# A change to a kernel

A Trainium2 kernel in Tile. Each change is traced through the code before it is run; then its result is given, and at the end why.

## The inputs

From the reference program:

~~~python
D_MODEL = 1024
BATCH = 1
SEQ = 256
DEPTH = 2
GRID_W = 64
CTX_LEN = 256
N_MIXERS = 2
N_HEADS = 16
N_KV_HEADS = 4
HEAD_DIM = D_MODEL // N_HEADS
GROUP = N_HEADS // N_KV_HEADS
Q_DIM = N_HEADS * HEAD_DIM
KV_DIM = N_KV_HEADS * HEAD_DIM
WINDOW = 128
BLOCK = 128
ROPE_THETA = 10000.0
ROPE_QUARTER = HEAD_DIM // 4
CONV_WIDTH = 3
D_FF = 2816
N_MOD = 9
RMS_EPS = 1e-6
NEG_INF = -1e30
HALF_STEP = 0.5
kernel_name = 'hybrid_shortconv_swa_macaron_dit'
_drawn_inputs = setup_inputs
def setup_inputs(seed: int = 0) -> dict:
    key = jax.random.key(seed)
    ks = jax.random.split(key, 16)
    n_conv = (DEPTH + 1) // N_MIXERS
    n_attn = DEPTH // N_MIXERS
    def w(k, shape, fan_in, gain=1.0):
        return gain * fan_in ** -0.5 * jax.random.normal(k, shape, jnp.float32)
    return {
        'x': jax.random.normal(ks[0], (BATCH, SEQ, D_MODEL), jnp.float32),
        'c': jax.random.normal(ks[1], (BATCH, D_MODEL), jnp.float32),
        'ctx': jax.random.normal(ks[2], (BATCH, CTX_LEN, D_MODEL), jnp.float32),
        'c_ctx': jax.random.normal(ks[3], (D_MODEL,), jnp.float32),
        'w_mod': w(ks[4], (DEPTH, D_MODEL, N_MOD * D_MODEL), D_MODEL, 0.5),
        'b_mod': 0.02 * jax.random.normal(ks[5], (DEPTH, N_MOD * D_MODEL), jnp.float32),
        'norm_g': 1.0 + 0.05 * jax.random.normal(ks[6], (DEPTH, 6, D_MODEL), jnp.float32),
        'ffn_w_gu': w(ks[7], (DEPTH, 2, D_MODEL, 2 * D_FF), D_MODEL),
        'ffn_w_down': w(ks[8], (DEPTH, 2, D_FF, D_MODEL), D_FF),
        'conv_w_in': w(ks[9], (n_conv, D_MODEL, 3 * D_MODEL), D_MODEL),
        'conv_w': w(ks[10], (n_conv, CONV_WIDTH, D_MODEL), CONV_WIDTH),
        'conv_w_out': w(ks[11], (n_conv, D_MODEL, D_MODEL), D_MODEL),
        'attn_w_qkv': w(ks[12], (n_attn, D_MODEL, Q_DIM + 2 * KV_DIM), D_MODEL),
        'attn_w_o': w(ks[13], (n_attn, Q_DIM, D_MODEL), Q_DIM),
        'attn_sink': 0.5 * jax.random.normal(ks[14], (n_attn, N_HEADS), jnp.float32),
    }
def setup_inputs(seed=0):
    import zlib
    import numpy as np
    out = dict(_drawn_inputs(seed))
    spreads = {}
    factors = {'attn_sink': 8.0}
    for name, (base, spread) in spreads.items():
        noise = np.random.default_rng([zlib.crc32(name.encode()), seed]).standard_normal(out[name].shape)
        drawn = base * np.exp(spread * noise) if base else spread * noise
        out[name] = __import__('jax').numpy.asarray(drawn.astype(out[name].dtype))
    for name, factor in factors.items():
        out[name] = (out[name] * factor).astype(out[name].dtype)
    return out
~~~

## The kernel

This version passes the check below. Parts that the changes do not touch are left out, as marked.

~~~python
from contextlib import ExitStack
import numpy as np
import concourse.bass as bass
import concourse.bacc as bacc
import concourse.tile as tile
from concourse import mybir
from concourse.bass_utils import run_bass_kernel_spmd
from concourse.masks import make_identity
F32 = mybir.dt.float32
F32R = mybir.dt.float32r
BF16 = mybir.dt.bfloat16
AF = mybir.ActivationFunctionType
ALU = mybir.AluOpType
AX = mybir.AxisListType
P = 128
D = 1024
KT = D // P
S = 256
N = 2 * S
DFF = 2816
FT = DFF // P
CHUNKS = {0: ((0, 7), (7, 14), (14, 22)), 2: ((0, 7), (7, 14), (14, 22)), 3: ((0, 7), (7, 14), (14, 22))}
HQ, HKV, HD = 16, 4, 64
GRID_W = 64
EPS = 1e-6
SLOT = 8
RING = 8
DOTS = [0, 3, 4, 5]
PAIRS = [1, 2, 6, 7]
ORDER = "ddwxzwdwdwswdwwsddwdss"
START = "c0 d000 d010 c1 d001 r0 d011 s0 r1 p0 s1 r2 p1 n04 d301 n06 n10 r3 n02 n00 n14 r4 d310 h0 t0 d400 r5 . d401 h1 d311 n12 d300 d411 h2 d410 . h3 r6 d500 r7 d510 h4 . t1 d501 d511 . n16 h5 h6 . h7 . . ."
RAW = 3
TAIL = [[[(0, 1), (2, 3), (4, 5), (6, 7)], [(0,), (1,), (2,), (3,), (4,), (5,), (6,), (7,)]], [[(0, 1), (2,), (3,), (4,), (5,), (6,), (7,)], [(0,), (1,), (2,), (3,), (4,), (5,), (6,), (7,)]], [[(0, 1), (2, 3), (4,), (5,), (6,), (7,)], [(0, 1), (2, 3), (4,), (5,), (6,), (7,)]], [[(0, 1), (2, 3), (4,), (5,), (6,), (7,)], [(0,), (1,), (2,), (3,), (4,), (5,), (6,), (7,)]]]
HEADS = [[[], []], [[(0, 1), (2,), (3,)], [(0,), (1,), (2,), (3,)]], [[(0, 1), (2,), (3,)], [(0,), (1,), (2,), (3,)]], [[], []]]
CONV_HEAD = 2
AT_TAIL = [(2.34, 3.97, 15.14, 16.36), (2.26, 3.97, 15.49, 17.43), (2.59, 3.6, 14.42, 17.25), (2.03, 2.96, 12.85, 16.35)]
AT_HEAD = [(2.1, 4.38, 12.64, 12.75), (3.64, 4.86, 13.86, 15.27), (3.45, 5.01, 14.82, 16.43), (1.54, 2.67, 12.39, 14.05)]
NMODS = (7, 6, 15)
PACE = 1
QUERIES = [(0, 1), (2, 3), (4,), (5,)]
LATE = 16
TURN = 3
SPARE = (0, 1, 0, 1, 0)
ATT = "s0 q6 s0 q7 x0 p s1 p s1 t00 x1 s2 r0 t01 t02 r1 s2 t03 v00 s3 v01 t10 t11 v02 s3 t12 v03 t13 v10 v11 t20 v12 s4 t21 v20 s4 v13 t22 t23 s5 t30 v21 s5 t31 v22 v30 v23 t32 t33 s6 t40 v31 s6 t41 v40 v32 o000 o001 t42 v41 v33 t43 o002 s7 t50 t51 o003 v50 v42 v43 s7 t52 t60 o010 v51 t53 t61 v52 v60 o011 t62 v53 t70 v61 t71 v62 t72 v70 t63 o012 v71 v63 t73 o013 v72 v73 o100 o101 o102 o103"
EXPT = 1
SCALE = "VAAG"
POOL = {0, 256, 2, 3, 1, 259, 260, 263, 264, 147, 148, 155, 156, 163, 165, 169, 170, 173, 176, 177, 178, 179, 54, 56, 58, 60, 61, 64, 68, 71, 72, 78, 91, 92, 94, 95, 223, 97, 99, 230, 103, 104, 233, 106, 235, 108, 236, 240, 114, 243, 245, 246, 247, 248, 249, 255}
X = slice(0, S)
Z = slice(S, N)
ALL = slice(0, N)
MODS = [(0, 1, 1), (0, 0, 1), (0, 2, 1), (0, 4, 1), (0, 3, 1), (0, 5, 1), (0, 7, 1), (0, 6, 1), (0, 8, 1),
        (1, 1, 1), (1, 0, 1), (1, 2, 1), (1, 4, 1), (1, 3, 1), (1, 5, 0), (1, 7, 0), (1, 6, 0), (1, 8, 0)]
def q_perm():
    heads = []
    for t in range(8):
        p, j = divmod(t, 4)
        heads += [8 * p + j, 8 * p + 4 + j]
    return np.concatenate([np.arange(h * HD, (h + 1) * HD) for h in heads])
def tiles_of(w):
    k, m = w.shape
    return w.reshape(k // P, P, m // P, P).transpose(2, 0, 1, 3)
def slots_of(seq):
    n = seq.shape[0]
    return seq.reshape(n // SLOT, SLOT, P, P).transpose(0, 2, 1, 3).reshape(n // SLOT, P, SLOT * P)
def halves_of(w):
    k = w.shape[0] // P
    return w.reshape(k // 2, 2, P, 2, 512).transpose(3, 0, 2, 1, 4).reshape(k, P, D)
def ffn_slots(w_gu, w_down, chunks):
    gu = tiles_of(w_gu)
    dn = tiles_of(w_down)
    out = []
    for a, b in chunks:
        out.append(slots_of(np.stack([gu[a:b], gu[FT + a:FT + b]], 1).reshape(-1, P, P)))
        out.append(slots_of(dn[:, a:b].reshape(-1, P, P)))
    return out
def lay_out(i):
    f = np.float32
    w = []
    w += ffn_slots(i["ffn_w_gu"][0, 0], i["ffn_w_down"][0, 0], CHUNKS[0])
    w[0][:4] = slots_of(w[0][:4].reshape(4, P, KT, P).transpose(2, 0, 1, 3).reshape(-1, P, P))
    ci = tiles_of(i["conv_w_in"][0]).reshape(3, 8, KT, P, P)
    w.append(slots_of(ci[[1, 2, 0]].transpose(1, 0, 2, 3, 4).reshape(-1, P, P)))
    w.append(slots_of(tiles_of(i["conv_w_out"][0]).reshape(-1, P, P)))
    w += ffn_slots(i["ffn_w_gu"][0, 1], i["ffn_w_down"][0, 1], CHUNKS[2])
    w += ffn_slots(i["ffn_w_gu"][1, 0], i["ffn_w_down"][1, 0], CHUNKS[3])
    qkv = i["attn_w_qkv"][0]
    pm = q_perm()
    q = slots_of(tiles_of(qkv[:, pm]).reshape(-1, P, P))
    v = qkv[:, D + 256:].reshape(2, 4, P, 256).transpose(0, 2, 1, 3).reshape(2, P, 1024)
    w += [q[:6], slots_of(tiles_of(qkv[:, D:D + 256]).reshape(-1, P, P)), v, q[6:]]
    w.append(halves_of(i["attn_w_o"][0][pm]))
    gu = tiles_of(i["ffn_w_gu"][1, 1]).reshape(2, FT, KT, P, P)
    w.append(slots_of(gu.transpose(1, 0, 2, 3, 4).reshape(-1, P, P)))
    w.append(halves_of(i["ffn_w_down"][1, 1]))
    wst = np.concatenate(w, 0)
    wm = i["w_mod"].reshape(2, D, 9, D).transpose(0, 2, 3, 1)
    wm = np.stack([wm[l, c] for l, c, _ in MODS]).reshape(len(MODS), KT, P, D)
    front = wm[:2].copy()
    wm[0] = front[:, DOTS].transpose(1, 0, 2, 3).reshape(KT, P, D)
    wide = front[:, PAIRS].reshape(2, 2, 2, P, KT, P).transpose(1, 4, 5, 0, 2, 3).reshape(2, 4, 2, P, 512)
    wm[1] = wide.transpose(0, 1, 3, 2, 4).reshape(KT, P, D)
    bm = i["b_mod"].reshape(2, 9, KT, P)
    bm = np.stack([bm[l, c] for l, c, _ in MODS]).transpose(2, 0, 1)
    ng = i["norm_g"].reshape(12, KT, P).transpose(2, 0, 1)
    cw = i["conv_w"][0].reshape(3, KT, P).transpose(2, 0, 1)
    xz = np.concatenate([i["x"][0], i["ctx"][0]], 0).reshape(N, KT, P).transpose(2, 1, 0)
    d = np.arange(HD)
    axis, half, quar = d // 32, (d // 16) % 2, d % 16
    tok = np.arange(S)
    inv = f(10000.0) ** (-(np.arange(16, dtype=f)) / f(16))
    pos = np.stack([(tok // GRID_W).astype(f), (tok % GRID_W).astype(f)])
    ang = pos[axis] * inv[quar][:, None]
    cos = np.tile(np.cos(ang), (2, 1)).astype(f)
    sin = np.tile(np.sin(ang), (2, 1)).astype(f)
    rot = np.zeros((P, P), f)
    for o in range(P):
        if half[o % HD] == 0:
            rot[o + 16, o] = -1.0
        else:
            rot[o - 16, o] = 1.0
    a = np.arange(P)
    m0 = np.where(a[None, :] <= a[:, None], 0.0, -1e30).astype(f)
    m1 = np.where(a[:, None] <= a[None, :], 0.0, -1e30).astype(f)
    cst = np.concatenate([cos, sin, cos * f(HD ** -0.5), sin * f(HD ** -0.5), rot, m0, m1], 1)
    cc = np.stack([i["c"].reshape(D), i["c_ctx"].reshape(D)])
    cp = cc.reshape(2, KT, P).transpose(2, 1, 0)
    vec = np.concatenate([cp.reshape(P, -1), bm.reshape(P, -1), ng.reshape(P, -1), cw.reshape(P, -1)], 1)
    arrays = dict(xz=xz, wst=wst, wmd=wm.reshape(-1, P, D), vec=vec, cst=cst, cc=cc.reshape(1, 2 * D),
                  snk=i["attn_sink"].reshape(1, HQ))
    return {k: np.ascontiguousarray(a) for k, a in arrays.items()}
CUTS = [(0, slice(0, 512)), (1, slice(0, 512)), (1, slice(0, S)), (1, slice(S, 512))]
class Kernel:
    def __init__(self, ctx, tc, a):
# ... lines 134 to 136 left out
        self.cp = ent(tc.tile_pool(name="cp", bufs=1))
        self.ring = ent(tc.tile_pool(name="ring", bufs=RING))
        self.wk = ent(tc.tile_pool(name="wk", bufs=2))
        self.ps = ent(tc.tile_pool(name="ps", bufs=4, space=bass.MemoryType.PSUM))
        self.st = ent(tc.tile_pool(name="st", bufs=2, space=bass.MemoryType.PSUM))
        self.ut = ent(tc.tile_pool(name="ut", bufs=2, space=bass.MemoryType.PSUM))
        self.slot_at = 0
        self.slots = {}
# ... lines 145 to 149 left out
        cp = self.cp
        crow = []
        for v in range(2):
            t = self.ring.tile([1, D], F32, name="crow", tag="raw", bufs=RAW)
# ... lines 154 to 156 left out
        self.vec = cp.tile([P, nvec], F32, name="vec")
# ... lines 158 to 163 left out
        self.xra = cp.tile([P, KT, N], F32, name="xr")
        self.xr = [self.xra[:, k] for k in range(KT)]
        self.one = cp.tile([P, 1], F32, name="one")
        nc.gpsimd.memset(self.one, 1.0)
        self.mean = cp.tile([P, 1], F32, name="mean")
        nc.gpsimd.memset(self.mean, 1.0 / D)
        self.mhalf = cp.tile([P, 2], F32, name="mhalf")
        nc.gpsimd.memset(self.mhalf, -0.5)
        self.ident = cp.tile([P, P], F32, name="ident")
        make_identity(nc, self.ident)
        self.sp = cp.tile([P, KT, 2], F32, name="sp")
        nc.scalar.activation(self.sp.rearrange("p k v -> p (k v)"), self.vec[:, 0:n0], AF.Silu)
        self.sc = [cp.tile([P, D], F32, name=f"sc{v}", tag=f"sc{v}") for v in range(2)]
        self.crow = crow
    def silu_rows(self, v):
        nc = self.nc
        for q in range(2):
            b = self.bank()
            nc.tensor.matmul(b, self.one[0:1, :].to_broadcast([1, P]), self.crow[v][:, q * 512:(q + 1) * 512], start=True, stop=True)
            nc.scalar.activation(self.sc[v][:, q * 512:(q + 1) * 512], b, AF.Silu)
    def load(self):
# ... lines 185 to 187 left out
        raw = self.ring.tile([P, SLOT * P], F32, name="raw", **(dict(tag="wmd", bufs=2) if spare else dict(tag="raw", bufs=RAW)))
        sub = nc.gpsimd if s in POOL else nc.vector
# ... lines 190 to 192 left out
        hi = self.ring.tile([P, SLOT * P], F32R, name="whi", tag="whi")
        lo = self.ring.tile([P, SLOT * P], F32R, name="wlo", tag="wlo")
        nc.scalar.activation(hi, raw, AF.Copy)
        d = sub.tensor_tensor(lo, raw, hi.bitcast(F32), ALU.subtract)
        if s in self.late:
            self.keep(d)
        return hi, lo
    def wslot(self, s):
        if s not in self.slots:
            assert s == self.slot_at, (s, self.slot_at)
            self.slots = {q: v for q, v in self.slots.items() if q > s - 12}
            self.slots[s] = self.load()
        return self.slots[s]
    def wtile(self, base, i):
        if base == 0 and i < 4 * KT:
            i = i % KT * 4 + i // KT
        s, j = divmod(i, SLOT)
        hi, lo = self.wslot(base + s)
        return hi[:, j * P:(j + 1) * P], lo[:, j * P:(j + 1) * P]
    def mod_fetch(self):
        m, j = divmod(self.mod_at, KT)
        self.mod_at += 1
        wt = self.ring.tile([P, D], F32, name="wmd", tag="wmd", bufs=2)
        self.nc.sync.dma_start(out=wt, in_=self.a["wmd"][m * KT + j])
        self.mod_due = (m, j, wt)
    def mod_step(self, last=False):
# ... lines 219 to 227 left out
        if j == 0:
            self.mods[l, c] = [self.cp.tile([P, KT], F32, name=f"mod{l}_{c}_{v}") for v in range(1 + both)]
# ... lines 230 to 239 left out
    def dot(self, wt, v, b, out):
        junk = self.wk.tile([P, D], BF16, name="junk", tag="junk", bufs=1)
        self.keep(self.nc.vector.tensor_tensor_reduce(junk, wt, self.sc[v], 1.0, b, ALU.mult, ALU.add, out))
    def keep(self, inst):
        self.tc.stamp_issue_order_token(inst.ins, "kept")
    def mods_until(self, n):
        while self.mod_at < n * KT:
            self.mod_step()
        if self.mod_due is not None:
            self.mod_step(True)
    def rms_of(self, parts, keep=lambda i: i):
        nc = self.nc
        prb = self.st.tile([P, 512], F32, name="prb", tag="st")
        pst = prb[:, S:S + 2]
        last = len(parts) - 1
# ... lines 255 to 257 left out
        ms = self.wk.tile([P, 2], F32, name="ms", tag="ms")
        keep(nc.vector.tensor_scalar(ms, pst, EPS, None, ALU.add))
        r = self.wk.tile([P, 2], F32, name="rr", tag="rr")
        nc.gpsimd.tensor_tensor(r, ms, self.mhalf, ALU.pow)
        return prb, r
    def spread(self, prb, r):
        for t in range(2):
            self.nc.tensor.transpose(prb[:, t * P:(t + 1) * P], r[:, t:t + 1].to_broadcast([P, P]), self.ident)
        return prb[:, :S]
    def half_bank(self):
        return self.ut.tile([P, 512], F32, name="ut", tag="ut")[:, :S]
    def new_h(self):
        self.h = [(self.cp.tile([P, N], F32R, name=f"hh{k}", tag=f"hh{k}"),
                   self.cp.tile([P, N], F32R, name=f"hl{k}", tag=f"hl{k}")) for k in range(KT)]
    def norms(self, v, y, parts, nxt):
        nc = self.nc
        sl = (X, Z)[v]
        pr = self.rms_of(parts)
# ... lines 276 to 278 left out
        for k in range(0, KT, 2):
            u = self.ut.tile([P, 512], F32, name="ut", tag="ut").rearrange("p (a s) -> p a s", a=2)
# ... lines 281 to 283 left out
            if k == 0:
                acc = sq = self.wk.tile([P, 2, S], F32, name="acc", tag="junk", bufs=1)
            else:
                sq = self.wk.tile([P, 2, S], F32, name="sq", tag="sq")
# ... lines 288 to 293 left out
        pr = self.rms_of([acc[:, 0]])
# ... lines 295 to 305 left out
    @staticmethod
    def weave(works, chain=None, at=()):
        at, t = list(at), 0.0
        for w in works:
            for us in w:
                t += us
                while at and t >= at[0]:
                    at.pop(0)
                    next(chain, None)
        for _ in chain or ():
            pass
    def groups(self, jobs, sl, rhs, base):
        nc = self.nc
        n = sl.stop - sl.start
        last = len(rhs) - 1
        for i, (rhi, rlo) in enumerate(rhs):
            for pt, w in jobs:
                whi, wlo = self.wtile(base, w + i)
                nc.tensor.matmul(pt[:, :n], whi, rhi[:, sl], start=i == 0, stop=False)
                nc.tensor.matmul(pt[:, :n], wlo, rhi[:, sl], start=False, stop=False)
                nc.tensor.matmul(pt[:, :n], whi, rlo[:, sl], start=False, stop=i == last)
            yield 3 * len(jobs) * n / 2350
    def bank(self):
        return self.ps.tile([P, 512], F32, name="mm", tag="mm")
    def hilo(self, pair, sl, src, sub=None, keep=False):
        hi, lo = pair
        self.nc.scalar.activation(hi[:, sl], src, AF.Copy)
        i = (sub or self.nc.vector).tensor_tensor(lo[:, sl], src, hi[:, sl].bitcast(F32), ALU.subtract)
        if keep:
            self.keep(i)
    def new_act(self, n):
        return [(self.cp.tile([P, N], F32R, name=f"ah{k}", tag=f"ah{k}"),
                 self.cp.tile([P, N], F32R, name=f"al{k}", tag=f"al{k}")) for k in range(n)]
    def new_y(self):
        return self.cp.tile([P, KT, N], F32, name="y", tag="y")
    def gate_up(self, sl, base, ms, act):
        nc = self.nc
        n = sl.stop - sl.start
        banks = [self.bank() for _ in range(2 * len(ms))]
        tiles = [(2 * m + q) * KT for m in ms for q in range(2)]
        if len(ms) == 1 and sl is ALL:
            for b, w in zip(banks, tiles):
                yield from self.groups([(b, w)], sl, self.h, base)
        else:
            for w in tiles:
                self.wtile(base, w)
            yield from self.groups(list(zip(banks, tiles)), sl, self.h, base)
        for i, m in enumerate(ms):
            pg, pu = banks[2 * i:2 * i + 2]
            sg = self.wk.tile([P, N], F32, name="sg", tag="tmp", bufs=3)
            nc.scalar.activation(sg[:, :n], pg[:, :n], AF.Silu)
            pr = self.wk.tile([P, N], F32, name="pr", tag="tmp", bufs=3)
            self.keep(nc.vector.tensor_mul(pr[:, :n], pu[:, :n], sg[:, :n]))
            self.hilo(act[m], sl, pr[:, :n], keep=True)
    def project(self, sl, base, ms, nk, act, y, part, fin=None):
        banks = [self.bank() for _ in ms]
        assert len(act) == nk
        for m in ms:
            self.wtile(base, m * nk + nk - 1)
        yield from self.groups([(p, m * nk) for p, m in zip(banks, ms)], sl, act, base)
        for p, m in zip(banks, ms):
            self.projected(sl, p, m, y, part, fin)
    def projected(self, sl, p, m, y, part, fin):
# ... lines 369 to 375 left out
        if part in ("last", "only"):
            parts, coef = fin
            if m == 0:
                parts.append(self.wk.tile([P, S], F32, name="accy", tag="accy0" if sl is X else "accy1", bufs=1))
                sq = parts[0]
            else:
                sq = self.wk.tile([P, S], F32, name="sqy", tag="sqy")
# ... lines 383 to 385 left out
            nc.scalar.activation(ym, ym, AF.Copy, scale=coef[:, m:m + 1])
    def tail(self, l, j, base, nk, act, y, part, nxt):
        coef = self.mods[l, 3 * j + 2]
        parts = [[], []]
        self.new_h()
        works = [[self.project(sl, base, ms, nk, act, y, part, (parts[v], coef[v])) for ms in TAIL[3 * l + j][v]]
                 for v, sl in enumerate((X, Z))]
        self.weave(works[0])
        self.weave(works[1], self.norms(0, y, parts[0], nxt), AT_TAIL[3 * l + j])
        return self.norms(1, y, parts[1], nxt)
    def pacer(self, nmods, njobs):
        todo = nmods * KT - self.mod_at
        state = [0, 0]
        def pace(weight=1):
            state[0] += weight
            while state[1] < min(todo, -(-todo * state[0] // njobs)):
                self.mod_step()
                state[1] += 1
        return pace
    def ffn(self, l, j, nxt, nmods, pending):
        base = self.slot_at if pending else 0
        m0 = sum(map(len, HEADS[3 * l + j - 1][0])) if pending else 2
        pace = self.pacer(nmods, PACE * (22 - m0) + 16)
        for ci, (a, b) in enumerate(CHUNKS[3 * l + j]):
            nk = b - a
            if ci == 0 and not pending:
                start = self.start()
                next(start)
            act = self.new_act(nk)
            if ci > 0:
                m0 = 0
            elif pending:
                self.weave([self.gate_up(X, base, ms, act) for ms in HEADS[3 * l + j - 1][0]], pending, AT_HEAD[3 * l + j - 1])
                self.weave([self.gate_up(Z, base, ms, act) for ms in HEADS[3 * l + j - 1][1]])
            else:
                for _ in self.gate_up(ALL, base, range(m0), act):
                    next(start, None)
            for m in range(m0, nk):
                self.weave([self.gate_up(ALL, base, [m], act)])
                pace(PACE)
            base += 2 * nk
            y = y if ci else self.new_y()
            part = ("first", "mid", "last")[ci]
            if ci < 2:
                for m in range(KT):
# ... lines 431 to 437 left out
    def row(self, coef, q, out):
        pt = self.st.tile([P, 512], F32, name="rt", tag="st")
        for j in range(4):
            k = 4 * q + j
            self.nc.tensor.transpose(pt[:, j * P:(j + 1) * P], coef[:, k:k + 1].to_broadcast([P, P]), self.ident)
        self.nc.scalar.activation(out, pt.rearrange("p (a s) -> p a s", a=2), AF.Copy)
    def token_major(self, b):
        self.xt[b] = [self.cp.tile([P, 512], F32, name="xt", tag=f"hh{4 + 2 * b + n}") for n in range(2)]
        for n in range(2):
            pt = self.st.tile([P, 512], F32, name="xp", tag="st")
            for j in range(4):
                self.nc.tensor.transpose(pt[:, j * P:(j + 1) * P], self.xr[4 * n + j][:, b * P:(b + 1) * P], self.ident)
            self.nc.vector.tensor_copy(self.xt[b][n], pt)
    def mean_square(self, src, ss, n):
        junk = self.wk.tile([P, 512], F32, name="sqt", tag="junk", bufs=1)
        self.nc.scalar.activation(junk[:, :src.shape[1]], src, AF.Square, scale=D ** -0.5, accum_out=ss[:, n:n + 1])
    def inv_rms(self, ss, keep=lambda i: i):
        ms = self.wk.tile([P, 1], F32, name="ms", tag="ms")
        keep(self.nc.vector.scalar_tensor_tensor(ms, ss[:, 0:1], EPS, ss[:, 1:2], ALU.add, ALU.add))
        if ss.shape[1] == 3:
            keep(self.nc.vector.tensor_add(ms, ms, ss[:, 2:3]))
        r = self.wk.tile([P, 1], F32, name="rr", tag="rr")
        self.nc.gpsimd.tensor_tensor(r, ms, self.mhalf[:, 0:1], ALU.pow)
        return r
    def part_of(self, n, bank, row, ss, y, keep=lambda i: i):
        self.mean_square(bank, ss, n)
        r = self.inv_rms(ss, keep) if n == 1 else None
        keep(self.nc.vector.tensor_mul(y.rearrange("p (a s) -> p a s", a=2), bank.rearrange("p (a s) -> p a s", a=2), row[n]))
        return r
    def last_part(self, product, banks, row, ss, y, keep=lambda i: i):
        for q in range(2):
            c = slice(q * S, (q + 1) * S)
            bank = banks[q][:, :S]
            product(bank, c)
            self.mean_square(bank, ss, 1 + q)
            if q == 1:
                r = self.inv_rms(ss, keep)
            keep(self.nc.vector.tensor_mul(y[:, c], bank, row[1][:, q]))
        return r
    def conv(self, l, nxt, nmods, pending):
        nc = self.nc
        base = self.slot_at
        act = self.new_act(KT)
        y = self.new_y()
        pace = self.pacer(nmods, KT - CONV_HEAD)
        def mix(sl, m, cg, u, b):
            n = sl.stop - sl.start
            nh = n // S
            cs = self.wk.tile([P, N], F32, name="sg", tag="tmp", bufs=3)
            nc.scalar.activation(cs[:, :n], cg[:, :n], AF.Copy)
            cu = self.wk.tile([P, nh, S + 2], F32, name="cu", tag="sq" if nh == 2 else "sqy")
            nc.vector.memset(cu[:, :, 0:S + 2:S + 1], 0.0)
            v3 = lambda t: t[:, :n].rearrange("p (h s) -> p h s", h=nh)
            nc.vector.tensor_mul(cu[:, :, 1:S + 1], v3(u), v3(cs))
            t = self.wk.tile([P, N], F32, name="pr", tag="tmp", bufs=3)
            nc.scalar.activation(v3(t), cu[:, :, 0:S], AF.Identity, scale=self.cw(0, m))
            nc.vector.scalar_tensor_tensor(v3(t), cu[:, :, 1:S + 1], self.cw(1, m), v3(t), ALU.mult, ALU.add)
            nc.vector.scalar_tensor_tensor(v3(t), cu[:, :, 2:S + 2], self.cw(2, m), v3(t), ALU.mult, ALU.add)
            nc.vector.tensor_mul(t[:, :n], b[:, :n], t[:, :n])
            self.hilo(act[m], sl, t[:, :n])
        def channel(sl, m):
            ps = [self.bank() for _ in range(3)]
            jobs = [(p, (3 * m + q) * KT) for q, p in enumerate(ps)]
            if sl is ALL:
                for q in jobs:
                    yield from self.groups([q], sl, self.h, base)
            else:
                for _, w in jobs:
                    self.wtile(base, w)
                yield from self.groups(jobs, sl, self.h, base)
            mix(sl, m, *ps)
        m0 = CONV_HEAD
# ... lines 510 to 517 left out
    def attention(self, pending):
        nc, cp, wk = self.nc, self.cp, self.wk
        base = self.slot_at
        act = [(cp.tile([P, N], F32R, name=f"ah{k}", tag=f"ah{k}"),
                cp.tile([P, N], F32R, name=f"al{k}", tag=f"al{k}")) for k in range(KT)]
        rt = self.ring.tile([P, 4, S], F32, name="rtab", tag="raw", bufs=RAW)
        nc.sync.dma_start(out=rt, in_=self.a["cst"][:, :4 * S].rearrange("p (a s) -> p a s", a=4))
        rtab = [rt[:, 0:2], rt[:, 2:4]]
        msk = wk.tile([P, 3 * P], F32, name="msk", tag="junk", bufs=1)
        nc.scalar.dma_start(out=msk, in_=self.a["cst"][:, 4 * S:])
        rot = wk.tile([P, P], F32, name="rot", tag="tmp", bufs=3)
        nc.scalar.activation(rot, msk[:, 0:P], AF.Copy)
        mib = wk.tile([P, 3 * P], BF16, name="mib", tag="tmp", bufs=3)
        mkb, idb = mib[:, :2 * P], mib[:, 2 * P:]
        nc.vector.tensor_copy(mkb, msk[:, P:])
        nc.vector.tensor_copy(idb, self.ident)
        snk = cp.tile([P, HQ], F32, name="snk")
        nc.scalar.dma_start(out=snk, in_=self.a["snk"].partition_broadcast(P))
        kt = []
        for i in range(2):
            t = cp.tile([P, 2, N], F32R, name="kt", tag=f"sc{i}")
            kt.append((t[:, 0], t[:, 1]))
        def rope(p, pair, tab):
            if next(odd) % 2:
                t, u = (wk.tile([P, S], F32, name=n, tag="sqy") for n in ("t1", "t3"))
            else:
                t, u = (lambda w: (w[:, 0], w[:, 1]))(wk.tile([P, 2, S], F32, name="t1", tag="tmp", bufs=3))
            nc.scalar.activation(t, p[:, X], AF.Copy)
            nc.gpsimd.tensor_tensor(u, t, tab[:, 0], ALU.mult)
            yield
            pr = self.bank()
            nc.tensor.matmul(pr[:, X], rot, t, start=True, stop=True)
            t2 = wk.tile([P, S], F32, name="t2", tag="accy0", bufs=1)
# ... lines 551 to 555 left out
        turning, odd = [], iter(range(1 << 30))
        def project(ts, sl, first, done):
            banks = [self.bank() for _ in ts]
            for i in range(len(ts)):
                self.wtile(base, (first + i) * KT)
            for i, us in enumerate(self.groups([(b, (first + j) * KT) for j, b in enumerate(banks)], sl, self.h, base)):
                if i == TURN and turning:
                    next(turning.pop(0), None)
                yield us
            for t, b in zip(ts, banks):
                done(t, b)
        def query(ts, first):
            def done(t, b):
                turning.append(rope(b, act[t], rtab[1]))
                next(turning[-1])
            return project(ts, X, first, done)
        def keyx(ts, first):
            def done(t, b):
                turning.append(rope(b, kt[t], rtab[0]))
                next(turning[-1])
            return project(ts, X, first, done)
        def keyz(ts, first):
            return project(ts, Z, first, lambda t, b: self.hilo(kt[t], Z, b[:, :S]))
        self.weave([query(ts, ts[0]) for ts in QUERIES] + [keyx((0,), 6), keyx((1,), 7)],
# ... lines 580 to 584 left out
        vt = cp.tile([P, 2, 4, HKV, P], F32R, name="vt", tag="y")
# ... lines 586 to 591 left out
        for t in range(4):
# ... lines 593 to 603 left out
            if t == EXPT:
                nc.scalar.activation(wk.tile([P, 1], F32, name="tb", bufs=1), self.one, AF.Exp, scale=dh.bitcast(F32)[:, 0, 0:1])
# ... lines 606 to 608 left out
        def scores(i):
            p2, qb, jp = units[i]
            m4, s4, n4, es, r4 = (wk.tile([P, 4], F32, name=n, tag=n, bufs=3) for n in ("m4", "s4", "n4", "es", "r4"))
            pe = [None] * 4
            if i % 3 == 1:
                spare = [self.ring.tile([P, 2, 2, S], F32, name="pe", tag="wmd", bufs=2) for _ in range(2)]
            rows = [slice(e * HD, (e + 1) * HD) for e in range(2)]
            qs = slice(qb * P, (qb + 1) * P)
            for jj in range(2):
# ... lines 618 to 624 left out
                for e in range(2):
# ... lines 626 to 631 left out
                    elif i % 3 == 2:
                        pe[c] = cp.tile([P, 2, S], F32, name="pe", tag=f"hh{c}")
# ... lines 634 to 653 left out
        def turn(i, kc):
            pe = soft[i]
            tp = self.ut.tile([P, 512], F32, name="tp", tag="ut")
            for c in range(4):
                nc.tensor.transpose(tp[:, c * P:(c + 1) * P], pe[c][:, kc // 2, kc % 2 * P:(kc % 2 + 1) * P], self.ident)
            q = 2 * kc
            th = cp.tile([P, 512], F32R, name="th", tag=f"hl{q}")
            tl = cp.tile([P, 512], F32R, name="tl", tag=f"hl{q + 1}")
            self.hilo((th, tl), ALL, tp)
            turned[i].append((th, tl))
        def values(i, kc):
            p2, qb, jp = units[i]
            if kc == 0:
                po[i] = self.st.tile([P, 512], F32, name="po", tag="st")[:, :S]
# ... lines 668 to 679 left out
        base_o = base + 2
        def out(b, n, bank, part=None):
            for k in range(KT) if part is None else range(2 * part, 2 * part + 2):
                wh, wl = (w[:, k % 2 * 512:(k % 2 + 1) * 512] for w in self.wslot(base_o + 4 * n + k // 2))
                oh, ol = (w[:, S + b * P:S + (b + 1) * P] for w in act[k])
                nc.tensor.matmul(bank, oh, wh, start=k == 0, stop=False)
                nc.tensor.matmul(bank, oh, wl, start=False, stop=False)
                nc.tensor.matmul(bank, ol, wh, start=False, stop=k == KT - 1)
        st = wk.tile([P, 8], F32, name="ss", bufs=1)
        ss = [[st[:, 4 * b + 2 * i:4 * b + 2 * i + 2] for i in range(2)] for b in range(2)]
        ys = {}
        def out_part(b, n, bank, keep=lambda i: i):
            ys[b, n] = wk.tile([P, 512], F32, name="yt", tag="sq")
            return self.part_of(n, bank, rows[0], ss[b][0], ys[b, n], keep)
        def residual(b, r, keep=lambda i: i):
            for n in range(2):
                x = self.xt[b][n]
                keep(nc.vector.scalar_tensor_tensor(x, ys[b, n], r, x, ALU.mult, ALU.add))
                self.mean_square(x, ss[b][1], n)
            r = self.inv_rms(ss[b][1], keep)
            dg = wk.tile([P, P], F32, name="dgx", tag="sqy")
            keep(nc.vector.tensor_scalar(dg, self.ident, r, None, ALU.mult))
            return dg
        def modulate(dgs):
            a, sh = self.mods[1, 7][0], self.mods[1, 6][0]
            pts = [(self.ut, self.st)[q % 2].tile([P, 2, S], F32, name="hp", tag=("ut", "st")[q % 2]) for q in range(4)]
# ... lines 706 to 711 left out
            for k in range(KT):
# ... lines 713 to 715 left out
                u = wk.tile([P, S], F32, name="u", tag="sqy")
# ... lines 717 to 719 left out
        def late_query(t):
            self.weave([query((t,), t - 6)])
        def rope_step():
            if turning:
                next(turning.pop(0), None)
        def row(j):
            self.row(self.mods[1, (5, 8)[j // 2]][0], j % 2, rows[j // 2][j % 2])
        def out_step(b, n, part):
            if part == 0:
                banks[b, n] = self.bank()
            out(b, n, banks[b, n], part)
            if part == 3:
                r = out_part(b, n, banks[b, n])
                if n == 1:
                    dgs.append(residual(b, r))
# ... lines 735 to 740 left out
        hs = [cp.tile([P, N], F32R, name="h4", tag=f"hl{k}") for k in range(KT)]
# ... lines 742 to 745 left out
        bank = self.bank()
# ... lines 747 to 755 left out
    def last_ffn(self, base, row):
        nc, cp, wk = self.nc, self.cp, self.wk
        act = []
        for m in range(FT):
            if m < 20:
                t = cp.tile([P, N], F32R, name="a4", tag=f"ah{m}" if m < 8 else f"al{m - 8}" if m < 16 else f"hh{m - 16}")
                act.append((t[:, :S], t[:, S:]))
            else:
                t = cp.tile([P, 2, S], F32R, name="a4", tag=f"sc{m - 20}")
                act.append((t[:, 0], t[:, 1]))
        yt = cp.tile([P, 2, 2, 512], F32, name="yt", tag="y")
# ... lines 767 to 769 left out
        st = wk.tile([P, 5], F32, name="ss", bufs=1)
        ss = [st[:, 0:2], st[:, 2:5]]
        def product(k, n, b, bank, c=slice(0, 512)):
            s = base + n * FT // 2 + k // 2
            wh, wl = (w[:, k % 2 * 512:(k % 2 + 1) * 512][:, c] for w in self.wslot(s))
            oh, ol = (w[:, b * P:(b + 1) * P] for w in act[k])
            nc.tensor.matmul(bank, oh, wh, start=k == 0, stop=False)
            nc.tensor.matmul(bank, oh, wl, start=False, stop=False)
            nc.tensor.matmul(bank, ol, wh, start=False, stop=k == FT - 1)
        def finish(b, r, cuts):
            for i, (n, c) in enumerate(cuts):
                x = self.xt[b][n][:, c]
                y = yt[:, b, n, c]
                if i < 2:
                    nc.vector.scalar_tensor_tensor(x, y, r, x, ALU.mult, ALU.add)
                else:
                    nc.scalar.activation(y, y, AF.Copy, scale=r)
                    nc.gpsimd.tensor_tensor(x, x, y, ALU.add)
                nc.sync.dma_start(out=self.a["out"][b * P:(b + 1) * P, n * 512 + c.start:n * 512 + c.stop], in_=x)
# ... lines 789 to 795 left out
        quarters = [self.bank(), self.st.tile([P, 512], F32, name="lb", tag="st")]
# ... lines 797 to 804 left out
        def rest(bank, c):
            for k in range(LATE, FT):
                product(k, 1, 1, bank, c)
        finish(1, self.last_part(rest, quarters, row, ss[1], yt[:, 1, 1]), CUTS[:1] + CUTS[2:])
    def start(self):
        nc = self.nc
        xn = self.new_y()
        b1 = self.cp.tile([P, KT, 1], F32, name="b1")
        nc.vector.tensor_scalar(b1[:, :, 0], self.bm(0), 1.0, None, ALU.add)
        sca = self.cp.tile([P, KT, 2], F32, name="sca")
        shi = self.cp.tile([P, KT, 2], F32, name="shi")
        self.new_h()
        def fetch(i, tag, bufs):
            wt = self.ring.tile([P, D], F32, name="wmd", tag=tag, bufs=bufs)
            self.keep(nc.sync.dma_start(out=wt, in_=self.a["wmd"][i]))
            return wt
        def fetch_late(i):
            for j in range(2):
                wt = self.cp.tile([P, 512], F32, name="wmq", tag=f"a{'hl'[j]}{i}")
                self.keep(nc.sync.dma_start(out=wt, in_=self.a["wmd"][KT + i, :, j * 512:(j + 1) * 512]))
                yield wt
# ... lines 826 to 845 left out
        def stats(v):
            h = (X, Z)[v]
            sq = [self.cp.tile([P, 2, S], F32, name="sq0", tag=f"a{'hl'[v]}{i}") for i in range(4)]
            for i in range(4):
                nc.scalar.activation(sq[i], self.xra[:, 2 * i:2 * i + 2, h], AF.Square)
            for i, q in ((0, 1), (2, 3), (0, 2)):
                keep(dve.tensor_add(sq[i], sq[i], sq[q]))
            keep(dve.tensor_add(sq[0][:, 0], sq[0][:, 0], sq[0][:, 1]))
            root[v] = self.rms_of([sq[0][:, 0]], keep)
        def spread(v):
            r = self.spread(*root[v])
            root[v] = r.rearrange("p (a s) -> p a s", a=1).to_broadcast([P, 2, S])
        def norm(v, k):
            h = (X, Z)[v]
            keep(dve.tensor_mul(xn[:, k:k + 2, h], self.xra[:, k:k + 2, h], root[v]))
        sums = {}
        def rows(a, b):
            for i in range(a, b):
                if i % KT == 0:
                    sums[i // KT] = self.ut.tile([P, 512], F32, name="ws", tag="ut")
                nc.tensor.matmul(sums[i // KT][0:2, :], self.sp[:, i % KT], wide[i], start=i % KT == 0,
                                 stop=i % KT == KT - 1)
        def turn(p):
            row = self.wk.tile([2, N], F32, name="row", tag="tmp", bufs=3)
            nc.scalar.activation(row, sums[p][0:2, :], AF.Copy)
            pt = self.st.tile([P, 512], F32, name="pt", tag="st")
            for j in range(4):
                nc.tensor.matmul(pt[:, 2 * j:2 * j + 2], row[:, j * P:(j + 1) * P], self.ident[0:2, 0:2], start=True,
                                 stop=True)
            k = slice(PAIRS[2 * p], PAIRS[2 * p] + 2)
            v = pt[:, 0:8].rearrange("p (c k v) -> p c k v", c=2, v=2)
            for t, i, b in ((sca, 0, b1[:, k, :]), (shi, 1, self.bm(1)[:, k].rearrange("p (k o) -> p k o", o=1))):
                keep(dve.tensor_add(t[:, k, :], v[:, i], b.to_broadcast([P, 2, 2])))
            g = self.g(0, 0)[:, k].rearrange("p (k o) -> p k o", o=1)
            keep(dve.tensor_mul(sca[:, k, :], sca[:, k, :], g.to_broadcast([P, 2, 2])))
        def dot(k, i, v):
            t, b = ((sca, b1[:, k]), (shi, self.bm(1)[:, k:k + 1]))[i]
            self.dot(dots[2 * DOTS.index(k) + i], v, b, t[:, k, v:v + 1])
            if i == 0:
                keep(dve.tensor_mul(t[:, k, v:v + 1], t[:, k, v:v + 1], self.g(0, 0)[:, k:k + 1]))
        def h(k):
            t = self.wk.tile([P, N], F32, name="sq", tag="sq")
            for v, sl in enumerate((X, Z)):
                nc.scalar.activation(t[:, sl], xn[:, k, sl], AF.Identity, scale=sca[:, k, v:v + 1],
                                     bias=shi[:, k, v:v + 1])
            self.hilo(self.h[k], ALL, t, keep=True)
# ... lines 892 to 899 left out
    def build(self):
        p = self.ffn(0, 0, (0, 1), NMODS[0], None)
        p = self.conv(0, (0, 2), NMODS[1], p)
        p = self.ffn(0, 2, (1, 0), NMODS[2], p)
        p = self.ffn(1, 0, (1, 1), 18, p)
        self.last_ffn(*self.attention(p))
        assert self.slot_at == self.a["wst"].shape[0], self.slot_at
        assert self.mod_at == len(MODS) * KT
def build(nc, shapes):
    a = {n: nc.dram_tensor("in_" + n, s, F32, kind="ExternalInput").ap() for n, s in shapes.items()}
    a["out"] = nc.dram_tensor("out_y", (S, D), F32, kind="ExternalOutput").ap()
    with tile.TileContext(nc, schedule_with_timeline_sim=True) as tc, ExitStack() as ctx:
        ctx.enter_context(tc.manual_schedule(engines={mybir.EngineType.PE}))
        Kernel(ctx, tc, a).build()
def kernel(**inputs):
    arrays = lay_out({k: np.asarray(v) for k, v in inputs.items()})
    nc = bacc.Bacc("TRN2", target_bir_lowering=False, num_devices=1)
    build(nc, {n: v.shape for n, v in arrays.items()})
    r = run_bass_kernel_spmd(nc, [{"in_" + n: v for n, v in arrays.items()}], core_ids=[0])
    y = r.results[0]["out_y"]
    return y.reshape(1, S, D)
~~~

## The check

Each version is built for the chip and then run in the instruction-level simulator with its race detector on. The run must end, and the outputs must be finite and agree with the reference within bounds. A version can fail by a data race, a semaphore race, a deadlock, NaN or inf, wrong values, a read of memory that it has not written, or a refusal by the build. The simulator fills memory that was never written with NaN and refuses most reads of bytes that still belong to an earlier tile. Tile gives a tile its slot at its first write; tiles of one tag take their slots in the order in which the code first writes them, while other ready work may be reordered; a deadlock over slots is found when the kernel is built.

## Change 1, to the kernel above

~~~diff
--- before.py
+++ after.py
@@ -19,7 +19,9 @@
 N = 2 * S
 DFF = 2816
 FT = DFF // P
-CHUNKS = {0: ((0, 7), (7, 14), (14, 22)), 2: ((0, 7), (7, 14), (14, 22)), 3: ((0, 7), (7, 14), (14, 22))}
+CHUNKS = {0: ((0, 7), (7, 14), (14, 22)), 2: ((0, 7), (7, 14), (14, 22)), 3: ((0, 6), (6, 14), (14, 22))}
+SEVEN = {3: 4}
+POOLED = (3, 4, 5)
 HQ, HKV, HD = 16, 4, 64
 GRID_W = 64
 EPS = 1e-6
@@ -29,7 +31,7 @@
 PAIRS = [1, 2, 6, 7]
 ORDER = "ddwxzwdwdwswdwwsddwdss"
 START = "c0 d000 d010 c1 d001 r0 d011 s0 r1 p0 s1 r2 p1 n04 d301 n06 n10 r3 n02 n00 n14 r4 d310 h0 t0 d400 r5 . d401 h1 d311 n12 d300 d411 h2 d410 . h3 r6 d500 r7 d510 h4 . t1 d501 d511 . n16 h5 h6 . h7 . . ."
-RAW = 3
+RAW = 6
 TAIL = [[[(0, 1), (2, 3), (4, 5), (6, 7)], [(0,), (1,), (2,), (3,), (4,), (5,), (6,), (7,)]], [[(0, 1), (2,), (3,), (4,), (5,), (6,), (7,)], [(0,), (1,), (2,), (3,), (4,), (5,), (6,), (7,)]], [[(0, 1), (2, 3), (4,), (5,), (6,), (7,)], [(0, 1), (2, 3), (4,), (5,), (6,), (7,)]], [[(0, 1), (2, 3), (4,), (5,), (6,), (7,)], [(0,), (1,), (2,), (3,), (4,), (5,), (6,), (7,)]]]
 HEADS = [[[], []], [[(0, 1), (2,), (3,)], [(0,), (1,), (2,), (3,)]], [[(0, 1), (2,), (3,)], [(0,), (1,), (2,), (3,)]], [[], []]]
 CONV_HEAD = 2
@@ -65,12 +67,17 @@
 def halves_of(w):
     k = w.shape[0] // P
     return w.reshape(k // 2, 2, P, 2, 512).transpose(3, 0, 2, 1, 4).reshape(k, P, D)
-def ffn_slots(w_gu, w_down, chunks):
+def ffn_slots(w_gu, w_down, chunks, seven=FT):
     gu = tiles_of(w_gu)
     dn = tiles_of(w_down)
     out = []
     for a, b in chunks:
-        out.append(slots_of(np.stack([gu[a:b], gu[FT + a:FT + b]], 1).reshape(-1, P, P)))
+        c = min(max(a, seven), b)
+        if a < c:
+            out.append(slots_of(np.stack([gu[a:c], gu[FT + a:FT + c]], 1).reshape(-1, P, P)))
+        for m in range(c, b, 2):
+            for f, k in ((FT, 0), (0, 0), (0, 4), (FT, 4)):
+                out.append(slots_of(gu[f + m:f + m + 2, k:k + 4].reshape(-1, P, P)))
         out.append(slots_of(dn[:, a:b].reshape(-1, P, P)))
     return out
 def lay_out(i):
@@ -82,7 +89,7 @@
     w.append(slots_of(ci[[1, 2, 0]].transpose(1, 0, 2, 3, 4).reshape(-1, P, P)))
     w.append(slots_of(tiles_of(i["conv_w_out"][0]).reshape(-1, P, P)))
     w += ffn_slots(i["ffn_w_gu"][0, 1], i["ffn_w_down"][0, 1], CHUNKS[2])
-    w += ffn_slots(i["ffn_w_gu"][1, 0], i["ffn_w_down"][1, 0], CHUNKS[3])
+    w += ffn_slots(i["ffn_w_gu"][1, 0], i["ffn_w_down"][1, 0], CHUNKS[3], SEVEN[3])
     qkv = i["attn_w_qkv"][0]
     pm = q_perm()
     q = slots_of(tiles_of(qkv[:, pm]).reshape(-1, P, P))
@@ -196,6 +203,18 @@
         d = sub.tensor_tensor(lo, raw, hi.bitcast(F32), ALU.subtract)
         if s in self.late:
             self.keep(d)
+        return hi, lo
+    def raw(self, s):
+        assert s == self.slot_at, (s, self.slot_at)
+        self.slot_at += 1
+        raw = self.ring.tile([P, SLOT * P], F32, name="raw", tag="raw", bufs=RAW)
+        self.nc.sync.dma_start(out=raw, in_=self.a["wst"][s])
+        return raw
+    def split(self, src, sub=None):
+        hi = self.ring.tile([P, SLOT * P], F32R, name="whi", tag="whi")
+        lo = self.ring.tile([P, SLOT * P], F32R, name="wlo", tag="wlo")
+        self.nc.scalar.activation(hi, src, AF.Copy)
+        (sub or self.nc.vector).tensor_tensor(lo, src, hi.bitcast(F32), ALU.subtract)
         return hi, lo
     def wslot(self, s):
         if s not in self.slots:
@@ -352,11 +371,99 @@
             yield from self.groups(list(zip(banks, tiles)), sl, self.h, base)
         for i, m in enumerate(ms):
             pg, pu = banks[2 * i:2 * i + 2]
-            sg = self.wk.tile([P, N], F32, name="sg", tag="tmp", bufs=3)
+            sg = self.wk.tile([P, N], F32, name="sg", tag="tmp", bufs=4)
             nc.scalar.activation(sg[:, :n], pg[:, :n], AF.Silu)
-            pr = self.wk.tile([P, N], F32, name="pr", tag="tmp", bufs=3)
+            pr = self.wk.tile([P, N], F32, name="pr", tag="tmp", bufs=4)
             self.keep(nc.vector.tensor_mul(pr[:, :n], pu[:, :n], sg[:, :n]))
             self.hilo(act[m], sl, pr[:, :n], keep=True)
+    def forms(self):
+        nc, ring = self.nc, self.ring
+        hf = self.cp.tile([P, KT, N], F32, name="hf", tag="y")
+        for k in (4, 0, 5, 1, 6, 2, 7, 3):
+            hi, lo = (t.bitcast(F32) for t in self.h[k])
+            (nc.gpsimd if k % 4 in (1, 3) else nc.vector).tensor_tensor(hf[:, k], hi, lo, ALU.add)
+        fx, fz, bx, bz = (hf[:, k:k + 4, h] for k in (0, 4) for h in (X, Z))
+        tiles = [[ring.tile([P, 4, S], F32R, name="tf", tag=t) for t in ("whi", "wlo")] for _ in range(3)]
+        front = [[t[:, Z] for t in self.h[k]] for k in range(4)]
+        nc.vector.tensor_tensor(fx, fx, fz, ALU.subtract)
+        nc.vector.tensor_tensor(fz, bz, fz, ALU.subtract)
+        nc.scalar.activation(tiles[0][0], fz, AF.Copy)
+        nc.vector.tensor_tensor(tiles[0][1], fz, tiles[0][0].bitcast(F32), ALU.subtract)
+        nc.vector.scalar_tensor_tensor(bz, fx, -1.0, bz, ALU.mult, ALU.subtract)
+        nc.scalar.activation(tiles[1][0], bz, AF.Copy)
+        nc.vector.tensor_tensor(tiles[1][1], bz, tiles[1][0].bitcast(F32), ALU.subtract)
+        for k, (hi, lo) in enumerate(front):
+            nc.scalar.activation(hi, fx[:, k], AF.Copy)
+            nc.vector.tensor_tensor(lo, fx[:, k], hi.bitcast(F32), ALU.subtract)
+        nc.vector.scalar_tensor_tensor(bx, bz, -1.0, bx, ALU.mult, ALU.subtract)
+        nc.scalar.activation(tiles[2][0], bx, AF.Copy)
+        nc.vector.tensor_tensor(tiles[2][1], bx, tiles[2][0].bitcast(F32), ALU.subtract)
+        t3, t2, t4 = ([(hi[:, k], lo[:, k]) for k in range(4)] for hi, lo in tiles)
+        b11, b21, b22 = ([(hi[:, h], lo[:, h]) for hi, lo in self.h[k:k + 4]] for k, h in ((0, X), (4, X), (4, Z)))
+        return b11, t3, t2, b21, [tuple(f) for f in front], t4, b22
+    def pair(self, s, forms, act):
+        nc = self.nc
+        b11, t3, t2, b21, t1, t4, b22 = forms
+        gp = lambda i: nc.gpsimd if i in POOLED else None
+        def product(bank, w, rhs, first=False):
+            hi, lo = w
+            for m in range(2):
+                out = bank[:, m * S:(m + 1) * S]
+                for k in range(4):
+                    c = slice((4 * m + k) * P, (4 * m + k + 1) * P)
+                    rh, rl = rhs[k]
+                    mm = lambda w, r, start=False, stop=False: nc.tensor.matmul(out, w, r, start=start, stop=stop, skip_group_check=True)
+                    mm(hi[:, c], rh, start=first and m == 0 and k == 0)
+                    mm(lo[:, c], rh)
+                    mm(hi[:, c], rl, stop=k == 3)
+        tmp = lambda name, tag, **kw: self.wk.tile([P, N], F32, name=name, tag=tag, **kw)
+        a11 = self.raw(s)
+        w = self.split(a11, gp(0))
+        ba = self.bank()
+        product(ba, w, b11, True)
+        yield
+        up = tmp("up", "tmp", bufs=4)
+        nc.scalar.activation(up, ba, AF.Copy)
+        a21 = self.raw(s + 1)
+        s3 = self.ring.tile([P, SLOT * P], F32, name="raw", tag="raw", bufs=RAW)
+        nc.vector.tensor_add(s3, a11, a21)
+        w = self.split(s3, gp(1))
+        a22 = self.raw(s + 2)
+        nc.vector.tensor_add(a21, a21, a22)
+        bb = self.bank()
+        product(bb, w, t3, True)
+        gz = tmp("gz", "tmp", bufs=4)
+        nc.scalar.activation(gz, bb, AF.Copy)
+        nc.vector.tensor_add(a11, a21, a11)
+        w = self.split(a11, gp(2))
+        product(ba, w, t2)
+        gx = tmp("gx", "sq")
+        nc.scalar.activation(gx, ba, AF.Copy)
+        a12 = self.raw(s + 3)
+        w = self.split(a12, gp(3))
+        bc = self.bank()
+        product(bc, w, b21, True)
+        nc.vector.tensor_add(up, up, bc)
+        w = self.split(a21, gp(4))
+        product(ba, w, t1)
+        nc.vector.tensor_add(gz, gz, ba)
+        nc.scalar.activation(gz, gz, AF.Silu, scale=-1.0)
+        w = self.split(a22, gp(5))
+        product(bb, w, t4)
+        nc.vector.tensor_add(gx, gx, bb)
+        nc.scalar.activation(gx, gx, AF.Silu, scale=-1.0)
+        nc.vector.tensor_add(a12, a11, a12)
+        w = self.split(a12, gp(6))
+        yield
+        product(ba, w, b22)
+        nc.vector.tensor_mul(up, up, gx)
+        nc.vector.tensor_mul(gz, gz, ba)
+        for m in range(2):
+            c = slice(m * S, (m + 1) * S)
+            for t, h in ((up, X), (gz, Z)):
+                hi, lo = act[m]
+                nc.scalar.activation(hi[:, h], t[:, c], AF.Copy)
+                nc.vector.tensor_tensor(lo[:, h], t[:, c], hi[:, h].bitcast(F32), ALU.subtract)
     def project(self, sl, base, ms, nk, act, y, part, fin=None):
         banks = [self.bank() for _ in ms]
         assert len(act) == nk
@@ -406,6 +513,7 @@
         base = self.slot_at if pending else 0
         m0 = sum(map(len, HEADS[3 * l + j - 1][0])) if pending else 2
         pace = self.pacer(nmods, PACE * (22 - m0) + 16)
+        forms = None
         for ci, (a, b) in enumerate(CHUNKS[3 * l + j]):
             nk = b - a
             if ci == 0 and not pending:
@@ -420,9 +528,23 @@
             else:
                 for _ in self.gate_up(ALL, base, range(m0), act):
                     next(start, None)
-            for m in range(m0, nk):
+            seven = SEVEN.get(3 * l + j, FT) - a
+            for m in range(m0, min(nk, seven)):
                 self.weave([self.gate_up(ALL, base, [m], act)])
                 pace(PACE)
+            if seven <= nk and forms is None:
+                forms = self.forms()
+            last = None
+            for m in range(max(m0, seven), nk, 2):
+                p = self.pair(base + 2 * m, forms, act[m:m + 2])
+                next(p)
+                for _ in last or ():
+                    pass
+                next(p)
+                last = p
+                pace(2 * PACE)
+            for _ in last or ():
+                pass
             base += 2 * nk
             y = y if ci else self.new_y()
             part = ("first", "mid", "last")[ci]
@@ -483,13 +605,13 @@
         def mix(sl, m, cg, u, b):
             n = sl.stop - sl.start
             nh = n // S
-            cs = self.wk.tile([P, N], F32, name="sg", tag="tmp", bufs=3)
+            cs = self.wk.tile([P, N], F32, name="sg", tag="tmp", bufs=4)
             nc.scalar.activation(cs[:, :n], cg[:, :n], AF.Copy)
             cu = self.wk.tile([P, nh, S + 2], F32, name="cu", tag="sq" if nh == 2 else "sqy")
             nc.vector.memset(cu[:, :, 0:S + 2:S + 1], 0.0)
             v3 = lambda t: t[:, :n].rearrange("p (h s) -> p h s", h=nh)
             nc.vector.tensor_mul(cu[:, :, 1:S + 1], v3(u), v3(cs))
-            t = self.wk.tile([P, N], F32, name="pr", tag="tmp", bufs=3)
+            t = self.wk.tile([P, N], F32, name="pr", tag="tmp", bufs=4)
             nc.scalar.activation(v3(t), cu[:, :, 0:S], AF.Identity, scale=self.cw(0, m))
             nc.vector.scalar_tensor_tensor(v3(t), cu[:, :, 1:S + 1], self.cw(1, m), v3(t), ALU.mult, ALU.add)
             nc.vector.scalar_tensor_tensor(v3(t), cu[:, :, 2:S + 2], self.cw(2, m), v3(t), ALU.mult, ALU.add)
@@ -525,9 +647,9 @@
         rtab = [rt[:, 0:2], rt[:, 2:4]]
         msk = wk.tile([P, 3 * P], F32, name="msk", tag="junk", bufs=1)
         nc.scalar.dma_start(out=msk, in_=self.a["cst"][:, 4 * S:])
-        rot = wk.tile([P, P], F32, name="rot", tag="tmp", bufs=3)
+        rot = wk.tile([P, P], F32, name="rot", tag="tmp", bufs=4)
         nc.scalar.activation(rot, msk[:, 0:P], AF.Copy)
-        mib = wk.tile([P, 3 * P], BF16, name="mib", tag="tmp", bufs=3)
+        mib = wk.tile([P, 3 * P], BF16, name="mib", tag="tmp", bufs=4)
         mkb, idb = mib[:, :2 * P], mib[:, 2 * P:]
         nc.vector.tensor_copy(mkb, msk[:, P:])
         nc.vector.tensor_copy(idb, self.ident)
@@ -541,7 +663,7 @@
             if next(odd) % 2:
                 t, u = (wk.tile([P, S], F32, name=n, tag="sqy") for n in ("t1", "t3"))
             else:
-                t, u = (lambda w: (w[:, 0], w[:, 1]))(wk.tile([P, 2, S], F32, name="t1", tag="tmp", bufs=3))
+                t, u = (lambda w: (w[:, 0], w[:, 1]))(wk.tile([P, 2, S], F32, name="t1", tag="tmp", bufs=4))
             nc.scalar.activation(t, p[:, X], AF.Copy)
             nc.gpsimd.tensor_tensor(u, t, tab[:, 0], ALU.mult)
             yield
@@ -866,7 +988,7 @@
                 nc.tensor.matmul(sums[i // KT][0:2, :], self.sp[:, i % KT], wide[i], start=i % KT == 0,
                                  stop=i % KT == KT - 1)
         def turn(p):
-            row = self.wk.tile([2, N], F32, name="row", tag="tmp", bufs=3)
+            row = self.wk.tile([2, N], F32, name="row", tag="tmp", bufs=4)
             nc.scalar.activation(row, sums[p][0:2, :], AF.Copy)
             pt = self.st.tile([P, 512], F32, name="pt", tag="st")
             for j in range(4):
@@ -913,7 +1035,7 @@
         Kernel(ctx, tc, a).build()
 def kernel(**inputs):
     arrays = lay_out({k: np.asarray(v) for k, v in inputs.items()})
-    nc = bacc.Bacc("TRN2", target_bir_lowering=False, num_devices=1)
+    nc = bacc.Bacc("TRN2", target_bir_lowering=False, num_devices=1, dynamic_dma_scratch_size=1024)
     build(nc, {n: v.shape for n, v in arrays.items()})
     r = run_bass_kernel_spmd(nc, [{"in_" + n: v for n, v in arrays.items()}], core_ids=[0])
     y = r.results[0]["out_y"]
~~~

### Trace

1. Hunks in order.
 - Constants: `CHUNKS[3]` becomes (0,6),(6,14),(14,22); `SEVEN = {3: 4}`; `POOLED`; `RAW` 3 to 6 (ring tag "raw").
 - `ffn_slots`: new argument `seven`; from that tile on, four slots per pair of m. `lay_out` passes `SEVEN[3]` for FFN 3 only.
 - New `raw` (tag "raw", `slot_at`) and `split` (tags "whi"/"wlo").
 - `gate_up`, `mix`, `rot`, `mib`, `rope`, `turn`: tag "tmp" from 3 to 4 bufs.
 - New `forms`: a tile `hf` under cp tag "y", six tiles under "whi"/"wlo", rewrites the Z half of `self.h[0..3]`.
 - New `pair`: banks ba, bb, bc from tag "mm"; tags "raw", "whi", "wlo", "tmp", "sq".
 - `ffn`: variables `seven`, `forms`, `last` and a loop over pairs.
 - `kernel`: `dynamic_dma_scratch_size=1024`.

2. Slot counts for FFN 3. Chunk (0,6): `c = min(max(0,4),6)` = 4, so 4·2·8 = 64 tiles are 8 slots, then m=4 gives 4 slots: 12 = 2·6. Chunk (6,14): c=6, no plain part, m=6,8,10,12 give 16 = 2·8. Chunk (14,22) the same. Each pair slot holds `gu[f+m:f+m+2, k:k+4]`, order (m,k), which matches `c = slice((4 * m + k) * P, ...)`. With `base + 2*m` for m=4 the first pair slot is base+8, where the plain gate/up ended. The assert `s == self.slot_at` holds.

3. Is the seven-product algebra right? Blocks: B11=fx, B12=fz, B21=bx, B22=bz. `fx - fz` is B11−B12 = −T1; `fz = bz - fz` is B22−B12 = T3; `bz = -fx - bz` is T1−B22 = −T2; `bx = -bz - bx` is T2−B21 = T4. On the weight side the slots are up-front a11, gate-front a21, gate-back a22, up-back a12. Taking the gate rows as negated, A2x = −a2x: s3 = a11+a21 is S3, a21+a22 is −S1, a21+a11 is −S2, a11+a12 is S4.
 Then ba = P1, +(−S2)(−T2) = P1+P6, +(−S1)(−T1) = U4, +S4·B22 = up Z. `up` = P1+P2 = up X. `gz` = P7+U4 = −gate Z. `gx` = U2+P7−P4 = −gate X. Both get `AF.Silu, scale=-1.0`, so the signs agree with the two products at the end.

4. PSUM bits in `product`. The start flag falls on m=0, k=0 only. The Trainium skill's PSUM page states that such a matmul clears the bits of the whole 2 KiB bank, and that a later one without the flag overwrites where the bit is clear. So m=1, k=0 overwrites columns 256 to 511, and later calls add. The reads of ba between its products are ordered by Tile's dependencies on the bank. The three banks of one pair and the next pair's ba need four "mm" slots, which the pool has.

5. Operands of the new Pool work. `forms` and `split` send Pool only SBUF tiles; PSUM reads stay on ScalarE and VectorE. `nc.vector.tensor_add(up, up, bc)` has one PSUM input. Legal.

6. Space. "raw" grows by 3·4096 = 12,288 bytes and "tmp" by 2048 bytes: 14,336 per partition. The descriptor carveout is 16 KiB by the skill's SBUF page; a cut to 1024 would free 15,360. The full total cannot be formed, since `__init__` is partly left out, but the growth is covered.

7. Live "raw" tiles in a pair: a11, a21, s3, a22, a12, five of six. The next pair's a11 takes the sixth, and s3 is freed once split. Six tf tiles take three of eight slots in each of "whi" and "wlo", leaving five pairs of slots. No cycle shows inside FFN 3.

8. When does `forms()` run? The lines are `seven = SEVEN.get(3 * l + j, FT) - a` and `if seven <= nk and forms is None:`.
 FFN 3, ci=0: a=0, nk=6, seven=4; 4 ≤ 6, so it runs once, before `new_y()` at that chunk. The earlier tile of tag "y" is the conv/FFN output consumed by `pending`, which the preceding `weave` has drained. Good there.
 FFN 0, ci=0: a=0, seven=22, nk=7: no. ci=1: a=7, seven=15, nk=7: no. ci=2: a=14, b=22, nk=8, seven = 22−14 = 8: 8 ≤ 8 is true, and `forms` is None. So `self.forms()` is called in FFN 0, although the pair loop `range(max(0,8), 8, 2)` is empty. FFN 2 has the same chunks and the same hit.

9. What does that call touch in FFN 0? `hf = self.cp.tile(..., tag="y")`, in pool cp with `bufs=1`. The live tile of that tag is y, made at ci=0 by `new_y()` and kept by `y = y if ci else self.new_y()`. Chunks 0 and 1 go into it under "first" and "mid". Its remaining uses come after `forms()` in the code: `tail` receives `y`, projects with part "last", and `norms(0, y, ...)` takes y. So y cannot be released before the tail, while the first write of `hf` (the Pool or VectorE add of hi and lo) needs that single slot.

10. Could reordering let the tail go first and free y? The "last" projection needs the down weights of chunk 2, whose slots are fetched by `self.wtile(base, m * nk + nk - 1)` in `project`, after `forms()`. These write new "whi" and "wlo" tiles. `forms` makes six tiles under the same two tags, and their first writes, such as `nc.scalar.activation(tiles[0][0], fz, AF.Copy)`, read `hf`. Tiles of one tag are first written in code order, so the down weights' "whi" tiles must follow the tf tiles.
 The chain: tf tiles wait for hf; hf waits for y's slot; y waits for the tail's projections and norms; the projections' matmuls wait for down weights in "whi"/"wlo"; those wait behind the tf tiles. The circle is closed and no schedule breaks it. Ring depth of eight does not help, since the order, not the count, binds.

11. Could an early load escape the circle? `wslot` calls `self.load()` only when asked, with `s == self.slot_at`, and the gate/up jobs of ci=2 stop at the last gate/up slot. The body of ffn after the chunk loop's `if ci < 2` is left out, but the down weights of the last chunk follow its gate/up slots in `wst`, and the printed pair section precedes any projection of that chunk. So none are loaded earlier.

12. Weighing. The algebra, layout, PSUM flags and operands close. The test with `<=` at `seven == nk` is certain on every schedule and is met in FFN 0, before FFN 3's pairs matter. Overwriting the Z half of h there would be harmless, because `tail` makes new h tiles; the slot cycle stops the build first. Forecast: a deadlock over the slots of "y" and "whi"/"wlo", found when the kernel is built.

Verdict before the run: it deadlocks (chance of passing: 4 in 100).

### Result

The version deadlocked.

~~~text
DeadlockException: Deadlock detected!
Tile hf_2687 (needed by I-2690, InstTensorTensor from kernel.py::384) is waiting for a slot of tag 'y' of pool 'cp' (bufs=1); all of that tag's slots are held by y_876.
Tile raw_2959 (needed by I-2960, InstDMACopy from kernel.py::197) is waiting for a slot of tag 'raw' (without tag= or offset=, a tile's tag is its name) of pool 'ring' (bufs=6); all of that tag's slots are held by raw_2744, raw_2750, raw_2815, raw_2821, raw_2887, raw_2893.
Tile wmd_5793 (needed by I-5794, InstDMACopy from kernel.py::235) is waiting for a slot of tag 'wmd' (without tag= or offset=, a tile's tag is its name) of pool 'ring' (bufs=2); all of that tag's slots are held by wmd_5715, wmd_5717.
If the tiles on a line above must be live at the same time, raise bufs= for their tag or give some of them another tag.
  line 1039, in kernel: build(nc, {n: v.shape for n, v in arrays.items()})
  line 1033, in build: with tile.TileContext(nc, schedule_with_timeline_sim=True) as tc, ExitStack() as ctx:
~~~

## Trying a fix

Step 8 found it: `seven <= nk` holds at 8 <= 8 in FFN 0's last chunk. The `hf_2687` waiting for tag `y`, held by `y_876`, is steps 9 and 10's wait. A repair must call `forms` only where the pair loop has a pair.

~~~diff
--- before.py
+++ after.py
@@ -533,5 +533,5 @@
                 self.weave([self.gate_up(ALL, base, [m], act)])
                 pace(PACE)
-            if seven <= nk and forms is None:
+            if seven < nk and forms is None:
                 forms = self.forms()
             last = None
~~~

With `<`, FFN 0 and FFN 2 end at 8 < 8 and skip `forms`, while FFN 3 still calls it at 4 < 6, before its `new_y()`. There `hf` is dead once the forms are built, and the tf tiles leave five slots per weight tag. What remains is FFN 3's untried part: the rounding of seven products, and left-out lines. The algebra and slot orders recount cleanly, so a pass is likely. Chance of passing: 86 in 100.

The patched version passed the check.

The run confirms the guard as the fault and shows that FFN 3's pairs pass with it; the patched version was not run on a chip. The patch cures the fault for the check and gives up nothing of the change. The try's "must call `forms` only where the pair loop has a pair" is too strong: another tag for `hf`, room permitting, would break the same wait. The printed code shows no second such guard.

## Why change 1 failed

The deciding rule: a tile gets its slot at its first write, and tiles of one tag are first written in code order. So a tile that waits for a held single slot also stops every later tile queued behind those computed from it. The check's statement gives the rule.

Before the change, each tile of tag "y" was first needed after the uses of the one before it, and, in the lines printed, "whi" and "wlo" held only weights loaded from `wst`, which depend on no "y" tile.

On a chip. The build stops while the instructions are being ordered, so no program exists and nothing reaches a chip.

The trace in hindsight. Steps 8 to 10 decided it, and they hold: the equality in FFN 0's last chunk, the single "y" slot, and the down weights ordered behind the `tf` tiles.

Step 6 assumed that the smaller DMA scratch frees the room, with part of `__init__` left out, and step 11 rested partly on the left-out rest of `ffn`. The pass of the patched version, which differs from the failing one in the guard alone, settles for the simulator, within the check's bounds, what steps 2 to 7 argued: slot layout, signs, PSUM flags, operands, space and ring depth.

To carry over. When a guard decides whether a setup call that allocates a single-slot tile runs, evaluate it with real numbers for every caller and chunk, including the equal case where the loop it prepares is empty, and ask who still holds that slot.
